# A change to a kernel

A Trainium2 kernel in raw Bass. Each change is traced through the code before it is run; then its result is given, and at the end why.

## The inputs

From the reference program:

~~~python
D_MODEL = 1024
BATCH = 1
SEQ = 256
DEPTH = 1
GRID_W = 64
CTX_LEN = 256
NA_HEADS = 8
NA_HEAD_DIM = 64
NA_WIDTH = NA_HEADS * NA_HEAD_DIM
WIN_H = 8
WIN_W = 16
NA_KEY_COLS = 2 * WIN_W
ML_HEADS = 4
ML_QK_DIM = 64
ML_V_DIM = 128
ML_QK_WIDTH = ML_HEADS * ML_QK_DIM
ML_WIDTH = ML_HEADS * ML_V_DIM
ML_CHUNK = 64
GATE_SOFTCAP = 15.0
ROPE_BASE = 10000.0
N_EXPERTS = 32
TOP_K = 4
D_EXPERT = D_MODEL
SWIGLU_ALPHA = 1.702
SWIGLU_LIMIT = 7.0
EXPERT_BLOCK = 128
NORM_EPS = 1e-6
NEG_INF = -1e30
CTX_SPLITS = (NA_WIDTH, NA_WIDTH, ML_QK_WIDTH, ML_WIDTH, 4 * ML_HEADS)
LAT_SPLITS = (NA_WIDTH, ML_QK_WIDTH, ML_WIDTH, D_MODEL, D_MODEL)
IN_SPLITS = CTX_SPLITS + LAT_SPLITS
N_CTX_COLS = 2 * NA_WIDTH + ML_QK_WIDTH + ML_WIDTH + 4 * ML_HEADS
N_IN_COLS = N_CTX_COLS + NA_WIDTH + ML_QK_WIDTH + ML_WIDTH + 2 * D_MODEL
DEPTH_2 = 2
CONV_DIM = 512
CONV_WIDTH = 3
RET_HEADS = 4
RET_HEAD_DIM = 128
RET_DIM = RET_HEADS * RET_HEAD_DIM
GLA_HEADS = 4
GLA_KEY_HEAD_DIM = 64
def setup_inputs(seed=0):
    out = dict(first_inputs(seed))
    for name, value in second_inputs(seed + 1).items():
        if name != "x":
            out[name + "_2"] = value
    return out
def setup_inputs(seed=0):
    import zlib
    import numpy as np
    out = dict(_drawn_inputs(seed))
    spreads = {}
    factors = {'g_ffn_post': 3.817, 'b_gate': 8.0, 'b_lin': 8.0, 'b_down': 8.0, 'gla_b_a_2': 3.249}
    for name, (base, spread) in spreads.items():
        noise = np.random.default_rng([zlib.crc32(name.encode()), seed]).standard_normal(out[name].shape)
        drawn = base * np.exp(spread * noise) if base else spread * noise
        out[name] = __import__('jax').numpy.asarray(drawn.astype(out[name].dtype))
    for name, factor in factors.items():
        out[name] = (out[name] * factor).astype(out[name].dtype)
    return out
~~~

## The kernel

This version passes the check below. Parts that the changes do not touch are left out, as marked.

~~~python
from contextlib import ExitStack
import numpy as np
# ... lines 3 to 8 stand in the diff
ACT = mybir.ActivationFunctionType
AX = mybir.AxisListType
P = 128
D = 1024
DC = D // P
T = 256
# ... lines 15 to 29 left out
FF = 2816
FC = FF // P
RING = 6
ARENA = 23760
# ... lines 34 to 38 left out
SLAB = DC * 512
VECS1 = {}
_n = 0
for _name, _k in (("c", 8), ("c_ctx", 8), ("b_ada", 48), ("g_mix_pre", 8), ("g_mix_post", 8), ("g_ffn_pre", 8),
                  ("g_ffn_post", 8), ("g_mlstm_head", 4)):
    VECS1[_name] = (_n, _k)
    _n += _k
NV1 = _n
VECS2 = {}
_n = 0
for _name, _k in (("norm_mix_pre_2", 8), ("conv_w_2", 12), ("ret_gn_w_2", 4), ("gla_b_a_2", 2), ("gla_gn_w_2", 4),
                  ("norm_mix_post_2", 8), ("norm_ffn_pre_2", 8), ("norm_ffn_post_2", 8)):
    VECS2[_name] = (_n, _k)
    _n += _k
NV2 = _n
# ... lines 54 to 57 left out
def constants():
# ... lines 59 to 62 left out
    out["ident"] = np.eye(P, dtype=f)
# ... lines 64 to 86 left out
    for a in range(2):
        for kc in range(GRID_W):
            for q in range(GRID_W):
                if inwin[kc, q]:
                    rel[31 * a + kc - q + 15, kc, 64 * a + q] = 1.0
                else:
                    rel[62, kc, 64 * a + q] = NEG
# ... lines 94 to 105 left out
CONST_SHAPES = {"ident": P, "tri": T, "ltri": T, "maskf": P, "maskb": P, "rot16": P, "rot64": P, "cos1": T, "sin1": T,
                "iota": 64, "pick": 2, "center": P, "retmask": RH * T, "invfreq": 1}
def build(nc, A, out):
    with ExitStack() as ctx:
        def sb(name, shape, dt=F32):
            return ctx.enter_context(nc.sbuf_tensor(name, shape, dt))
# ... lines 112 to 118 stand in the diff
        ones = sb("ones", [P, T])
        xT = sb("xT", [P, DC, T])
        vT = sb("vT", [P, NV1])
        v2T = sb("v2T", [P, 2 * NV2])
        mod = sb("mod", [P, 48])
        modc = sb("modc", [P, 16])
        gains = sb("gains", [P, 2, DC])
# ... lines 126 to 132 stand in the diff
                n = int(np.prod(s))
                v = arenaA[:, at:at + n]
                if len(s) == 2:
# ... lines 136 to 140 left out
            assert at <= ARENA, at
# ... lines 142 to 148 left out
        xin = arenaA[:, 8 * 512:8 * 512 + 4096].rearrange("p (a b) -> p a b", a=4)
        at = 8 * 512 + 4096 + 1024 + 16 * 129 + 1024 + 512 + 1024
        sq = arenaA[:, at:at + 4096].rearrange("p (a b) -> p a b", a=DC)
        wml = arenaA[:, at + 4096:at + 4096 + 2 * 896].rearrange("p (a b) -> p a b", a=2)
        hml = arenaA[:, at + 4096 + 1792:at + 4096 + 1792 + 1024].rearrange("p (a b) -> p a b", a=2)
# ... lines 154 to 158 left out
        vin2 = small[:, 128:256]
        relrhs = small[:, 256:304]
        lfb = small[:, 304:320]
        keyb = small[:, 320:352].rearrange("p (a b) -> p a b", a=4)
        gt1 = small[:, 352:384].rearrange("p (a b) -> p a b", a=4)
        gt2 = small[:, 384:416].rearrange("p (a b) -> p a b", a=4)
# ... lines 165 to 173 stand in the diff
        h2T = at(0, DC, T)
        accT = at(2048, DC, T)
        h2N = at(4096, TT, D)
# ... lines 177 to 208 left out
        hT = at(0, DC, T)
# ... lines 210 to 230 left out
        wa2 = at(23056, T)
        center = at(23312, P)
        lgt = at(2048, 2, T)
# ... lines 234 to 239 stand in the diff
        v2c = sb("v2c", [P, NV2])
        V2 = lambda n: v2c[:, VECS2[n][0]:VECS2[n][0] + VECS2[n][1]]
        outN = at(4096, TT, D)
        slabs2 = [(n, ("w_in_2", 8, C2[n], w)) for n, w in (
# ... lines 244 to 246 left out
        slabs2 += [(f"br{x}", (f"w_branch_{x}_2", 4, 0, 1024)) for x in "abc"]
        slabs2 += [(f"out{i}", ("w_out_2", 8, 512 * i, 512)) for i in range(2)]
        for i in range(6):
            w = min(512, FF - 512 * i)
# ... lines 251 to 259 stand in the diff
            groups2 += [("act", n, f"{n}_{i}") for i in range(k)]
        for x in "abc":
            groups2 += [("act", f"g{x}{i // 2}", f"gate{x}_{i}") for i in range(4)]
        for x in "abc":
            groups2 += [("dve", f"br{x}", f"br{x}_{i}") for i in range(4)]
        groups2 += [("act", f"out{i // 2}", f"out_{i}") for i in range(4)]
        for i in range(6):
            groups2 += [("act", f"fg{i}", f"fg_{2 * i + k}") for k in range(2 if i < 5 else 1)]
            groups2 += [("dve", f"fu{i}", f"fu_{2 * i + k}") for k in range(2 if i < 5 else 1)]
        groups2 += [("none", f"fd{i}", f"fd_{i}") for i in range(len(DOWN))]
        G2 = {n: k for k, (_, _, n) in enumerate(groups2)}
        NG2 = len(groups2)
        NACT2 = sum(b == "act" for b, _, _ in groups2)
        NDVE2 = sum(b == "dve" for b, _, _ in groups2)
        def emptied2(g, L):
# ... lines 275 to 280 stand in the diff
        c_const, c_pos, c_sin, c_rot, c_rope, c_conv = [sem(n) for n in ("c_const", "c_pos", "c_sin", "c_rot", "c_rope", "c_conv")]
        c_wa2, c_lg, c_abs, c_exp, c_ln, c_cum = [sem(n) for n in ("c_wa2", "c_lg", "c_abs", "c_exp", "c_ln", "c_cum")]
        r_s, r_p, r_o, r_oc, r_c, r_cc = [sem(n) for n in ("r_s", "r_p", "r_o", "r_oc", "r_c", "r_cc")]
# ... lines 284 to 289 stand in the diff
        n_sq = sem("n_sq")
        n_sum = sem("n_sum")
        n_par = sem("n_par")
# ... lines 293 to 316 left out
        moe_in = [sem(f"moe_in{i}") for i in range(RING)]
# ... lines 318 to 334 left out
        moe_add = sem("moe_add")
        consts_in = sem("consts_in")
        x_in = sem("x_in")
# ... lines 338 to 343 stand in the diff
        vecs_turned = sem("vecs_turned")
        x_turned = sem("x_turned")
# ... lines 346 to 393 left out
        w_in = A["w_in"][0].rearrange("(c p) n -> p c n", p=P)
        w_ada = A["w_ada"][0].rearrange("(c p) n -> p c n", p=P)
        slabs = [(f"ada{i}", w_ada[:, :, 512 * i:512 * i + 512]) for i in range(4)]
        slabs += [("na_k", w_in[:, :, C_NAK:C_NAV]), ("na_v", w_in[:, :, C_NAV:C_MLK]),
# ... lines 398 to 400 left out
                  ("rel0", A["rel"][:, 0:4096]), ("rel1", A["rel"][:, 4096:8192]),
# ... lines 402 to 404 left out
        slabs += [("b_na", A["w_branch_na"][0].rearrange("(c p) n -> p c n", p=P)),
                  ("b_ml", A["w_branch_ml"][0].rearrange("(c p) n -> p c n", p=P))]
        w_out = A["w_out"][0].rearrange("(c p) n -> p c n", p=P)
        slabs += [(f"out{i}", w_out[:, :, 512 * i:512 * i + 512]) for i in range(2)]
        S1 = {n: k for k, (n, _) in enumerate(slabs)}
        N1 = len(slabs)
        assert N1 % RING == 0
        def slab_view(n, c):
            words = int(np.prod(slabs[n][1].shape[1:]))
            v = ring[:, (n % RING) * SLAB:(n % RING) * SLAB + words]
# ... lines 415 to 424 left out
        G1 = {n: k for k, (_, n) in enumerate(groups)}
        def emptied(g):
            by = groups[g][0]
            return (lin_act if by == "act" else lin_dve), sum(b == by for b, _ in groups[:g + 1])
        def freed(n):
# ... lines 430 to 438 left out
            return lin_done, max(g for nm, g in G1.items() if nm.startswith(name)) + 1
        def slot(j):
            return ring[:, j * SLAB:(j + 1) * SLAB].rearrange("p (c n) -> p c n", c=DC)
        two = lambda b: b.rearrange("p (a b) -> p a b", a=2)
# ... lines 443 to 445 left out
        def _(sp):
            for t in range(2):
# ... lines 448 to 453 stand in the diff
                sp.dma_start(dst, src).then_inc(slab_in[n % RING], 16)
            def expert_slab(e, j):
                w = A[("w_gate", "w_lin", "w_down")[j // 2]][0]
                src = w[e, :, 512 * (j % 2):512 * (j % 2) + 512] if isinstance(e, int) else \
                    w[bass.DynSlice(e, 1), :, 512 * (j % 2):512 * (j % 2) + 512].rearrange("a k n -> (a k) n")
                sp.dma_start(slot(j), src.rearrange("(c p) n -> p c n", p=P)).then_inc(moe_in[j], 16)
            for j in range(RING):
                sp.wait_ge(*freed(N1 - RING + j))
                expert_slab(0, j)
            with sp.Fori(1, E) as e:
                for j in range(RING):
                    sp.wait_ge(moe_used, e * RING + (j - RING + 1))
                    expert_slab(e, j)
            sp.wait_ge(npass_set, 1)
            npass = sp.value_load(npass_sb[0:1, 0:1], min_val=1, max_val=MAXPASS)
            with sp.If(npass > 1):
                with sp.Fori(1, npass) as p:
                    with sp.Fori(0, E) as e:
# ... lines 472 to 489 stand in the diff
            sp.wait_ge(out_done, 16 * TT)
        @block.scalar
        def _(act):
# ... lines 493 to 497 left out
            for n in FIRST:
                act.dma_start(K[n][:, :], A[n]).then_inc(first_in, 16)
            for name, (r, k) in VECS1.items():
                src = A[name]
                src = src if len(src.shape) == 1 else src.rearrange("a b -> (a b)")
                act.dma_start(vin[r:r + k, :], src.rearrange("(a b) -> a b", b=P)).then_inc(vec_in, 16)
            for L in range(2):
# ... lines 505 to 517 stand in the diff
                act.wait_ge(ada_rows, i + 1)
                if i:
                    act.wait_ge(lin_done, G1[f"ada{i - 1}"] + 1)
                act.activation(adaRow[i], bank[G1[f"ada{i}"] % 4][:, :], ACT.Copy).then_inc(ada_copied, 1)
            for c in range(DC):
# ... lines 523 to 528 stand in the diff
            act.activation(rstd, bank[6][:, :], ACT.Copy).then_inc(par_copied, 1)
            act.wait_ge(ms_done, 1)
            act.activation(colA[:, 0:4], colA[:, 0:4], ACT.Sqrt).then_inc(root_done, 1)
# ... lines 532 to 538 left out
            def empty(name, dst, func=ACT.Copy, scale=1.0, src=None):
# ... lines 540 to 542 left out
                act.activation(dst, src(b) if src else b, func, scale=scale).then_inc(lin_act, 1)
# ... lines 544 to 553 left out
            for m in range(2):
                empty(f"na_q{m}", naQ[:, 2 * m:2 * m + 2, :], scale=NA_D ** -0.5, src=two)
            empty("ml_q0", mlQ[:, :, :], scale=ML_D ** -0.5, src=two)
            for m in range(2):
                empty(f"ml_o{m}", mlO[:, 2 * m:2 * m + 2, :], ACT.Sigmoid, src=two)
# ... lines 559 to 564 left out
            for i in range(2 * NA_H):
# ... lines 566 to 573 left out
                if i < 8:
# ... lines 575 to 577 left out
                    dst = (gNA if i < 4 else gML)[:, 2 * (i % 4):2 * (i % 4) + 2, :]
                    empty(name, dst, ACT.Sigmoid, src=two)
# ... lines 580 to 582 left out
                act.activation(PT[:, :, qt * P:(qt + 1) * P], bank[6][:, :].rearrange("p (a b) -> p a b", a=4),
                               ACT.Copy).then_inc(na_pts, 1)
# ... lines 585 to 604 left out
            def norm(k, src, before=None):
                for c in (0, 4):
                    if before is not None:
                        act.wait_ge(x_done, before + c + 4)
                    act.activation(sq2[:, c:c + 4, :], src[:, c:c + 4, :], ACT.Square).then_inc(n_sq, 1)
                act.wait_ge(n_par, k + 1)
                act.activation(nrow, bank[6][:, 0:T], ACT.Copy).then_inc(n_parc, 1)
# ... lines 612 to 619 left out
            act.dma_start(posi.bitcast(I32), A["positions_2"][0].partition_broadcast(P)).then_inc(pos_in, 16)
            for dst, src in moe_loads:
                act.dma_start(dst, src).then_inc(moe_const, 16)
# ... lines 623 to 636 left out
            for g in range(4):
                act.wait_ge(h2_turned, g + 1)
                act.activation(h2N[:, g // 2, (g % 2) * 512:(g % 2) * 512 + 512], bank[g][:, :], ACT.Copy).then_inc(h2_copied, 1)
# ... lines 640 to 645 left out
            act.activation(weightT[0:E, :], bank[6][0:E, 0:T], ACT.Copy).then_inc(rt_wts, 1)
            act.wait_ge(npass_set, 1)
            npass = act.value_load(npass_sb[0:1, 0:1], min_val=1, max_val=MAXPASS)
            def gathered(n, a):
                act.wait_ge(moe_x, n + 1)
                act.activation(xg, bank[0][:, :], ACT.Copy).then_inc(moe_xs, 1)
            def turned(n, a):
                act.wait_ge(moe_xt, n + 1)
                act.activation(xeT[:, a, :], bank[1][:, :], ACT.Copy).then_inc(moe_xts, 1)
            gathered(0, 0)
            turned(0, 0)
            with act.Fori(0, npass) as p:
                with act.Fori(0, E // 2) as j:
                    it = act.snap(p * (E // 2) + j)
                    act.wait_ge(moe_swt, it + 1)
                    act.activation(selWT, bank[7][:, 0:T], ACT.Copy).then_inc(moe_swts, 1)
                    for a in range(2):
# ... lines 663 to 667 left out
                        act.activation(aT, bank[2][:, :], ACT.Copy).then_inc(moe_ats, 1)
# ... lines 669 to 676 left out
            act.dma_start(retmask, A["retmask"].rearrange("p (a b) -> p a b", a=RH)).then_inc(c_const, 16)
            act.dma_start(center, A["center"]).then_inc(c_const, 16)
            with act.Fori(0, 2) as L:
                act.wait_ge(n_row, L * 4 + 3)
                norm(L * 4 + 3, xT, L * (2 * DC) + DC)
                def empty(name, dst, func=ACT.Copy, scale=1.0, src=None):
                    act.wait_ge(*made2(name, L))
                    b = bank[G2[name] % 4][:, :]
                    act.activation(dst, src(b) if src else b, func, scale=scale).then_inc(c_act, 1)
                for i in range(2):
                    empty(f"cu_{i}", convU[:, 2 * i:2 * i + 2, :], src=two)
                for i in range(2):
                    empty(f"cb_{i}", convB[:, 2 * i:2 * i + 2, :], src=two)
                for i in range(2):
                    empty(f"cc_{i}", convC[:, 2 * i:2 * i + 2, :], src=two)
                for i in range(2):
                    empty(f"rq_{i}", retQ[:, 2 * i:2 * i + 2, :], src=two)
                for i in range(2):
                    empty(f"rk_{i}", retK[:, 2 * i:2 * i + 2, :], src=two)
                for i in range(2):
                    empty(f"rv_{i}", retV[:, i, :])
                for i in range(2):
                    empty(f"rg_{i}", retG[:, 2 * i:2 * i + 2, :], ACT.Silu, src=two)
                empty("gq_0", glaQ, scale=GD ** -0.5, src=two)
                empty("gk_0", glaK, src=two)
                for i in range(2):
                    empty(f"gv_{i}", glaV[:, i, :])
                for i in range(2):
                    empty(f"gr_{i}", glaR[:, 2 * i:2 * i + 2, :], ACT.Silu, src=two)
# ... lines 706 to 712 left out
                def gate_group(k):
# ... lines 714 to 716 left out
                    empty(f"gate{x}_{i}", gates[x][:, 2 * i:2 * i + 2, :], ACT.Sigmoid, src=two)
                act.wait_ge(c_cum, L + 1)
                for h in range(RH):
# ... lines 720 to 722 left out
                    act.activation(headY[:, h, :], bank[6][:, 0:T], ACT.Copy).then_inc(r_oc, 1)
                    act.wait_ge(r_c, L * 4 + (h + 1))
                    act.activation(headY[:, h, :], bank[7][:, 0:T], ACT.Copy)
# ... lines 726 to 728 left out
                for m in range(2):
# ... lines 730 to 737 left out
                    for hh in range(2):
# ... lines 739 to 741 left out
                            act.wait_ge(h_y, L * 2 + 1)
                        act.wait_ge(r_o, L * 8 + (5 + h))
                        act.activation(headY[:, h, :], bank[6][:, 0:T], ACT.Copy)
# ... lines 745 to 750 stand in the diff
                act.wait_ge(c_act, L * NACT2 + (sum(b == "act" for b, _, _ in groups2[:G2["out_3"] + 1])))
# ... lines 752 to 761 stand in the diff
                ins.then_inc(fin_t, 1)
                act.wait_ge(fin_t, L + 1)
                norm(L * 4 + 6, ffT)
        @block.tensor
        def _(pe):
            def slab(name):
                n = S1[name]
                pe.wait_ge(slab_in[n % RING], 16 * (n // RING + 1))
                return slab_view(n, slabs[n][1].shape[1])
            def open_bank(name):
                g = G1[name]
                if g < 4:
                    pe.wait_ge(x_copied, 2 * DC)
                else:
# ... lines 776 to 783 stand in the diff
                if c >= 4:
                    pe.wait_ge(x_copied, 2 * (c - 4) + 2)
# ... lines 786 to 791 stand in the diff
                for c in range(DC):
                    r = 32 * (c % 4)
                    last = pe.matmul(b[r:r + 32, :], scol[:, c, :], w[:, c, :], start=(c < 4), stop=(c >= 4), skip_group_check=True)
# ... lines 795 to 808 left out
            pe.wait_ge(v2_copied, 1)
            for c in range(DC):
                r = 32 * (c % 4)
                last = pe.matmul(bank[6][r:r + 32, :], ones[:, 0:32], sq[:, c, :], start=(c < 4), stop=(c >= 4), skip_group_check=True)
# ... lines 813 to 818 left out
            for t in range(4):
                last = pe.matmul(bank[5][:, t * P:(t + 1) * P], colA[:, t:t + 1].to_broadcast([P, P]), K["ident"][:, :],
                                 start=True, stop=True)
            last.then_inc(rstd_row, 1)
            def feat(name, w, m, half, rhs, dst, kc=DC, base=0):
                for c in range(kc):
                    last = pe.matmul(dst, w[:, c, base + m * P:base + (m + 1) * P], rhs(c), start=(c == 0), stop=(c == kc - 1))
# ... lines 826 to 830 left out
            for nm, tiles in (("na_k", 4), ("na_v", 4), ("ml_k", 2), ("ml_v", 4)):
                w = slab(nm)
                for m in range(tiles):
                    b = open_bank(f"{nm}{m}")
                    if nm in ("na_k", "ml_k"):
                        last = feat(nm, w, m, 0, both, b[:, :])
# ... lines 837 to 846 left out
            def pair(name, w, i, rhs, kc=DC):
# ... lines 848 to 864 left out
            for dr in range(2):
                own = K["tri"][:, 0:128] if dr == 0 else K["ltri"][:, 128:256]
                for k, tt in enumerate(order[dr]):
                    dst = bank[6][:, 8 * tt + 4 * dr:8 * tt + 4 * dr + 4]
# ... lines 869 to 996 left out
            def norm(k, n0):
                for c in range(DC):
# ... lines 999 to 1001 left out
                    last = pe.matmul(bank[6][r:r + 32, 0:T], ones[:, 0:32], sq2[:, c, :], start=(c < 4), stop=(c >= 4),
                                     skip_group_check=True)
# ... lines 1004 to 1049 left out
            def gather(n, a):
                for t in range(TT):
                    for k in range(2):
                        last = pe.matmul(bank[0][k * SLOTS:(k + 1) * SLOTS, :], selS[:, a, t, :], h2N[:, t, k * 512:(k + 1) * 512],
                                         start=(t == 0), stop=(t == TT - 1), skip_group_check=True)
                last.then_inc(moe_x, 1)
            def turn(n):
                pe.wait_ge(moe_xs, n + 1)
                for q in range(4):
                    last = pe.transpose(bank[1][:, q * P:(q + 1) * P], xg[:, q * P:(q + 1) * P], K["ident"][:, :])
                last.then_inc(moe_xt, 1)
            def products(n, w, b, lhsT, bias):
                for k in range(2):
                    pe.wait_ge(moe_in[2 * w + k], n * 16 + 16)
                if bias is not None:
                    for k in range(2):
                        pe.matmul(bank[b][k * SLOTS:(k + 1) * SLOTS, :], bias, braw[0:E, w, k * 512:(k + 1) * 512],
                                  start=True, stop=False, skip_group_check=True)
                for c in range(DC):
                    for k in range(2):
                        last = pe.matmul(bank[b][k * SLOTS:(k + 1) * SLOTS, :], lhsT(c), slot(2 * w + k)[:, c, :],
                                         start=(c == 0 and bias is None), stop=(c == DC - 1), skip_group_check=True)
# ... lines 1072 to 1077 left out
            with pe.Fori(0, npass) as p:
                with pe.Fori(0, E // 2) as j:
                    it = pe.snap(p * (E // 2) + j)
                    pe.wait_ge(moe_sel, it + 2)
                    for t in range(TT):
                        last = pe.transpose(bank[7][:, t * P:(t + 1) * P], selW[:, t, :], K["ident"][:, :])
                    last.then_inc(moe_swt, 1)
                    for a in range(2):
# ... lines 1086 to 1091 left out
                        for q in range(4):
                            last = pe.transpose(bank[2][:, q * P:(q + 1) * P], ea[:, q * P:(q + 1) * P], K["ident"][:, :])
# ... lines 1094 to 1108 left out
                        last.then_inc(moe_sc, 1)
            pe.matmul(bank[5][:, 0:1], K["ident"][:, :], ones[:, 0:1], start=True, stop=True).then_inc(c_lin, NG2)
            pe.wait_ge(moe_add, npass * (4 * E // 2) + 4)
# ... lines 1112 to 1121 stand in the diff
                        pe.wait_ge(*emptied2(g - 4, L))
                    return bank[g % 4]
                def pair2(w, name, i, rhs, kc=DC):
                    b = open2(name)
                    for j in range(2):
                        last = feat(name, w, 2 * i + j, j, rhs, b[:, j * T:(j + 1) * T], kc)
                    last.then_inc(c_lin, 1)
                def rows2(w, name, t):
                    b = open2(name)
                    for c in range(DC):
                        last = pe.matmul(b[:, :], hT[:, c, t * P:(t + 1) * P], w[:, c, :], start=(c == 0), stop=(c == DC - 1))
                    last.then_inc(c_lin, 1)
                norm(L * 4 + 3, (L * 4 + 3) * DC)
                pe.wait_ge(c_h, L * (2 * DC) + DC)
                lat2 = lambda c: hT[:, c, :]
                for nm in ("cu", "cb", "cc", "rq", "rk"):
                    w = slab2(nm)
                    for i in range(2):
                        pair2(w, f"{nm}_{i}", i, lat2)
                w = slab2("rv")
                rows2(w, "rv_0", 0)
                pe.wait_ge(*emptied2(G2["rk_1"], L))
# ... lines 1144 to 1149 left out
                w = slab2("rg")
                for i in range(2):
                    pair2(w, f"rg_{i}", i, lat2)
                for nm in ("gq", "gk"):
                    pair2(slab2(nm), f"{nm}_0", 0, lat2)
                w = slab2("gv")
                for t in range(2):
                    rows2(w, f"gv_{t}", t)
                w = slab2("gr")
                for i in range(2):
                    pair2(w, f"gr_{i}", i, lat2)
                w = slab2("ga")
                b = open2("ga_0")
                for c in range(DC):
                    last = pe.matmul(b[0:GR, 0:T], w[:, c, :], hT[:, c, :], start=(c == 0), stop=(c == DC - 1))
                last.then_inc(c_lin, 1)
                pe.wait_ge(*emptied2(G2["ga_0"], L))
# ... lines 1167 to 1172 left out
                def gate_group(k):
                    x, i = order[k]
                    pair2(slab2(f"g{x}{i // 2}"), f"gate{x}_{i}", i % 2, lat2)
# ... lines 1176 to 1210 left out
                def head_rows(k):
                    pe.wait_ge(h_col, L * 2 + (k + 1))
                    for h in range(4):
                        for t in range(TT):
                            last = pe.matmul(bank[4 + h // 2][:, (h % 2) * T + t * P:(h % 2) * T + (t + 1) * P],
                                             hcol[:, 2 * h + t:2 * h + t + 1].to_broadcast([P, P]), K["ident"][:, :],
# ... lines 1217 to 1221 left out
                for m in range(2):
                    for b in range(4):
# ... lines 1224 to 1234 left out
                        for hh in range(2):
                            s = 64 * hh
                            last = pe.matmul(bank[4 + hh][r:r + 64, col:col + w], glaEk[s:s + 64, k % 2, :], glaEq[s:s + 64, k % 2, 0:w],
                                             start=True, stop=True, skip_group_check=True)
# ... lines 1239 to 1252 left out
                for x, y in (("a", yA), ("b", yB), ("c", yC)):
                    w = slab2(f"br{x}")
                    for i in range(4):
                        pair2(w, f"br{x}_{i}", i, lambda c, y=y: y[:, c, :], 4)
                pe.wait_ge(c_dve, L * NDVE2 + 12)
                for i in range(4):
# ... lines 1259 to 1277 stand in the diff
            for g in range(4):
                for k in range(4):
                    c = 4 * (g % 2) + k
                    last = pe.transpose(bank[g][:, k * P:(k + 1) * P], xT[:, c, (g // 2) * P:(g // 2 + 1) * P], K["ident"][:, :])
                last.then_inc(fin_t, 1)
        @block.vector
        def _(dve):
# ... lines 1285 to 1293 left out
            vcol = lambda n: vT[:, VECS1[n][0]:VECS1[n][0] + VECS1[n][1]]
            dve.tensor_tensor(scol[:, :, 0], vT[:, 0:8], stage[:, 0:8], ALU.mult)
            dve.tensor_tensor(scol[:, :, 1], vT[:, 8:16], stage[:, 8:16], ALU.mult).then_inc(silu_done, 1)
            for c in range(DC):
                dve.wait_ge(x_turned, c + 1)
                dve.tensor_copy(xT[:, c, :], bank[c % 4][:, 0:T]).then_inc(x_copied, 1)
                dve.tensor_copy(hAll[:, c, T:512], bank[c % 4][:, T:512]).then_inc(x_copied, 1)
            ba = VECS1["b_ada"][0]
# ... lines 1302 to 1321 left out
            for c in range(DC):
                dve.tensor_tensor(hAll[:, c, 0:T], xT[:, c, :], bank[5][:, 0:T], ALU.mult)
# ... lines 1324 to 1386 left out
            for h in range(ML_H):
# ... lines 1388 to 1414 left out
                for dr in range(2):
                    i = 2 * h + dr
                    dve.wait_ge(ml_o, i + 1)
                    for qt in range(2):
                        dst = hml[:, qt, h * P:(h + 1) * P]
# ... lines 1420 to 1430 left out
                for qt in range(2):
                    dst = hml[:, qt, h * P:(h + 1) * P]
# ... lines 1433 to 1438 left out
            for h in range(ML_H):
                for qt in range(2):
                    dst = hml[:, qt, h * P:(h + 1) * P]
# ... lines 1442 to 1460 left out
            row = bank[7][:, 0:T]
            def residual(src):
                for k in (0, 4):
# ... lines 1464 to 1467 left out
                    dve.tensor_tensor(xT[:, k:k + 4, :], xT[:, k:k + 4, :], tmpx[:, k:k + 4, :], ALU.add).then_inc(x_done, 4)
# ... lines 1469 to 1486 left out
            for c in range(DC):
                dve.tensor_tensor(tmpx[:, c, :], xT[:, c, :], row, ALU.mult).then_inc(n_xn, 1)
# ... lines 1489 to 1528 left out
            for g in range(4):
                dve.wait_ge(acc_ps, g + 1)
                dve.tensor_copy(accT[:, 2 * g:2 * g + 2, :], two(bank[g][:, :])).then_inc(moe_add, 1)
# ... lines 1532 to 1536 left out
            with dve.Fori(0, npass) as p:
                with dve.Fori(0, E // 2) as j:
# ... lines 1539 to 1549 left out
                        ins = dve.tensor_copy(expertSel[0:E, a, :], K["ident"][0:E, bass.DynSlice(e2 + a, 1)].to_broadcast([E, SLOTS]))
# ... lines 1551 to 1563 left out
                    for g in range(4):
                        dve.wait_ge(moe_sc, it * 4 + (g + 1))
                        dve.tensor_tensor(accT[:, 2 * g:2 * g + 2, :], accT[:, 2 * g:2 * g + 2, :],
                                          two(bank[6 + g % 2][:, :]), ALU.add).then_inc(moe_add, 1)
# ... lines 1568 to 1571 left out
            with dve.Fori(0, 2) as L:
# ... lines 1573 to 1577 left out
                def residual(src, n):
                    for k in (0, 4):
# ... lines 1580 to 1583 left out
                        dve.tensor_tensor(xT[:, k:k + 4, :], xT[:, k:k + 4, :], tmpx[:, k:k + 4, :], ALU.add).then_inc(x_done, 4)
# ... lines 1585 to 1588 left out
                for c in range(DC):
                    dve.scalar_tensor_tensor(out=hT[:, c, :], in0=xT[:, c, :], scalar=V2("norm_mix_pre_2")[:, c:c + 1], in1=row,
                                             op0=ALU.mult, op1=ALU.mult).then_inc(c_h, 1)
                dve.wait_ge(*emptied2(G2["cc_1"], L))
# ... lines 1593 to 1632 left out
                def heads(k, y, gain, gate_):
# ... lines 1634 to 1638 left out
                    for m in range(2):
                        link(dve.tensor_tensor(headY[:, 2 * m:2 * m + 2, :], headY[:, 2 * m:2 * m + 2, :], two(bank[4 + m][:, :]), ALU.mult))
# ... lines 1641 to 1644 left out
                heads(0, yB, V2("ret_gn_w_2"), retG)
                for m in range(2):
# ... lines 1647 to 1653 left out
                    for hh in range(2):
                        if m:
                            dve.wait_ge(r_o, L * 8 + (5 + hh))
                        for b in range(4):
# ... lines 1658 to 1660 left out
                            c0 = 64 * (b % 2)
                            ins = dve.tensor_tensor(glaP[r:r + 64, hh, col:col + w], bank[4 + hh][r:r + 64, col:col + w],
                                                    K["tri"][r:r + 64, c0:c0 + w], ALU.mult)
                        ins.then_inc(l_p, 1)
                heads(1, yC, V2("gla_gn_w_2"), glaR)
                for x, g_ in (("a", gateA), ("b", gateB), ("c", gateC)):
                    for i in range(4):
                        g = G2[f"br{x}_{i}"]
                        dve.wait_ge(*made2(f"br{x}_{i}", L))
                        mg = mergedC[:, 2 * i:2 * i + 2, :]
                        gg = g_[:, 2 * i:2 * i + 2, :]
                        if x == "a":
                            if i == 0:
                                dve.wait_ge(*emptied2(G2["gatec_3"], L))
                            dve.tensor_tensor(mg, two(bank[g % 4][:, :]), gg, ALU.mult).then_inc(c_dve, 1)
                        else:
                            link(dve.tensor_tensor(gg, two(bank[g % 4][:, :]), gg, ALU.mult))
                            dve.tensor_tensor(mg, mg, gg, ALU.add).then_inc(c_dve, 1)
                link(dve.tensor_copy(gpost[:, :], V2("norm_mix_post_2")))
                norm(L * 4 + 4)
                residual(mixC, 0)
# ... lines 1682 to 1694 stand in the diff
                assert steps[0] == LINKS, steps[0]
            for g in range(4):
                dve.wait_ge(fin_t, 2 + g + 1)
                dve.tensor_copy(outN[:, g // 2, (g % 2) * 512:(g % 2 + 1) * 512], bank[g][:, :]).then_inc(fin_c, 1)
        @block.gpsimd
        def _(pool):
            pool.wait_ge(ones_set, 1)
            src = A["rpb"][0].rearrange("h r d -> d h r")
            with nc.allow_non_contiguous_dma(reason="a small table turned"):
# ... lines 1704 to 1707 left out
                pool.dma_start(bg[:, :], A["b_mlstm_gates"][0].rearrange("a b -> (a b)").partition_broadcast(P)).then_inc(bg_in, 16)
            pool.wait_ge(x_done, 2 * DC)
            for L in range(2):
# ... lines 1711 to 1716 stand in the diff
    from concourse.bass_utils import run_bass_kernel_spmd as _run
    nc = _bacc.Bacc("TRN2", target_bir_lowering=False, num_devices=1)
    arrays, aps = {}, {}
    for name, a in list(inputs.items()) + list(constants().items()):
        a = _np.ascontiguousarray(a)
        arrays[f"in_{name}"] = a
        aps[name] = nc.dram_tensor(f"in_{name}", a.shape, mybir.dt.from_np(a.dtype), kind="ExternalInput").ap()
# ... lines 1724 to 1727 left out
~~~

## The check

Each version is built for the chip and then run in the instruction-level simulator with its race detector on. The run must end, and the outputs must be finite and agree with the reference within bounds. A version can fail by a data race, a semaphore race, a deadlock, NaN or inf, wrong values, a read of memory that it has not written, or a refusal by the build. The simulator fills memory that was never written with NaN and refuses most reads of bytes that still belong to an earlier tile. The race detector takes semaphore waits and drains, with what follows from them, as order. Queue order serves between TensorE's matmuls and transposes, except in the row-tile case below; on another engine it does not order a compute instruction's write after an earlier compute instruction's read, whatever the distance. It also counts as data races, when nothing orders them, two engines on one PSUM bank and 32-partition quadrant, reads included; two matmuls from different row tiles of one tiling mode into one bank and quadrant; and two Pool instructions in which different Q7 cores both read or both write the same 16 partitions, the cores being counted from each operand's start partition. A wait on an engine's compute instruction covers its earlier compute instructions. Most reads of SBUF or PSUM bytes last written under another tensor's name are refused, padding included.

## Change 1, to the kernel above

~~~diff
--- before.py
+++ after.py
@@ -3,6 +3,7 @@
 import concourse.bass as bass
 from concourse import mybir
 F32 = mybir.dt.float32
+F32R = mybir.dt.float32r
 I32 = mybir.dt.int32
 U32 = mybir.dt.uint32
 ALU = mybir.AluOpType
@@ -112,7 +113,9 @@
         def sem(name):
             return ctx.enter_context(nc.semaphore(name))
         bank = [ctx.enter_context(nc.psum_tensor(f"bank{i}", [P, 512], F32)) for i in range(8)]
+        ring_at = -(-nc.sbuf_base // 32) * 32
         ring = sb("ring", [P, RING * SLAB])
+        ringR = nc.alloc_sbuf_tensor_at("ring_rounded", [P, RING * SLAB], F32R, offset=ring_at)
         K = {n: sb("k_" + n, [P, w]) for n, w in CONST_SHAPES.items() if n not in ("retmask", "center", "cos1", "sin1")}
         cossin = sb("cossin", [P, 2 * T])
         K["cos1"], K["sin1"] = cossin[:, 0:T], cossin[:, T:2 * T]
@@ -126,7 +129,9 @@
         stage = sb("stage", [P, 64])
         colA = sb("colA", [P, 8])
         scol = sb("scol", [P, DC, 32])
+        arena_at = -(-nc.sbuf_base // 32) * 32
         arenaA = sb("arenaA", [P, ARENA])
+        arenaR = nc.alloc_sbuf_tensor_at("arena_rounded", [P, ARENA], F32R, offset=arena_at)
         def carve(*shapes):
             at, got = 0, []
             for s in shapes:
@@ -165,9 +170,9 @@
         bg = small[:, 416:432]
         lsg = small[:, 432:464].rearrange("p (a b) -> p a b", a=4)
         nst = small[:, 464:560]
-        def at(off, *shape):
+        def at(off, *shape, buf=arenaA):
             n = int(np.prod(shape))
-            v = arenaA[:, off:off + n]
+            v = buf[:, off:off + n]
             if len(shape) == 2:
                 v = v.rearrange("p (a b) -> p a b", a=shape[0])
             return v
@@ -234,6 +239,10 @@
         lab = at(2560, 2, T)
         lln = at(3072, 2, T)
         fT = at(4096, FC, T)
+        fLo = at(11776, FC, T)
+        hLo = at(17936, DC, T)
+        fH, fL = at(4096, FC, T, buf=arenaR), at(11776, FC, T, buf=arenaR)
+        hH, hL = at(0, DC, T, buf=arenaR), at(17936, DC, T, buf=arenaR)
         fS = at(9728, 4, 512)
         ffT = at(2048, DC, T)
         posi, posf, ang, kf = [at(11792 + 256 * k, T) for k in range(4)]
@@ -251,9 +260,14 @@
             slabs2 += [(f"fg{i}", ("w_ffn_gate_2", 8, 512 * i, w)), (f"fu{i}", ("w_ffn_up_2", 8, 512 * i, w))]
         DOWN = [(0, 4)] + [(4 + 3 * k, 3) for k in range(6)]
         slabs2 += [(f"fd{i}", ("w_ffn_down_2", k, c0 * P, 1024)) for i, (c0, k) in enumerate(DOWN)]
-        N2 = len(slabs2)
-        assert N2 % RING == 0
-        S2 = {n: k for k, (n, _) in enumerate(slabs2)}
+        load2 = dict(slabs2)
+        SPLIT = [n for n, _ in slabs2 if n.startswith(("fg", "fu", "fd"))]
+        slots2 = []
+        for n, _ in slabs2:
+            slots2 += [n, n + "_hi"] if n in SPLIT else [n]
+        slots2 += [None] * (-len(slots2) % RING)
+        N2 = len(slots2)
+        S2 = {n: k for k, n in enumerate(slots2) if n}
         groups2 = []
         for n, k in (("cu", 2), ("cb", 2), ("cc", 2), ("rq", 2), ("rk", 2), ("rv", 2), ("rg", 2), ("gq", 1), ("gk", 1),
                      ("gv", 2), ("gr", 2), ("ga", 1)):
@@ -275,6 +289,20 @@
             by = groups2[g][0]
             n = sum(b == by for b, _, _ in groups2[:g + 1])
             return (c_act, L * NACT2 + n) if by == "act" else (c_dve, L * NDVE2 + n)
+        def cleared2(n, L):
+            k = n - RING
+            while slots2[k % N2] is None:
+                k -= RING
+            g = max(g for g, (_, s, _) in enumerate(groups2) if s == slots2[k % N2].removesuffix("_hi"))
+            return c_lin, L * NG2 + (g + 1 + (NG2 if k >= 0 else 0))
+        def loaded2(name, L):
+            n = S2[name]
+            mine = [k for k in range(n % RING, N2, RING) if slots2[k] in load2]
+            return slab_in[n % RING], L * (16 * len(mine)) + 16 * (N1 // RING + mine.index(n) + 1)
+        def place2(name, buf=ring):
+            _, chunks, _, w = load2[name.removesuffix("_hi")]
+            at0 = (S2[name] % RING) * SLAB
+            return buf[:, at0:at0 + chunks * w].rearrange("p (c n) -> p c n", c=chunks)
         def made2(name, L):
             return c_lin, L * NG2 + (NG2 + G2[name] + 1)
         c_lin, c_act, c_dve, c_h, c_chain = [sem(n) for n in ("c_lin", "c_act", "c_dve", "c_h", "c_chain")]
@@ -284,6 +312,9 @@
         h_sum, h_ms, h_root, h_col, h_row, h_y = [sem(n) for n in ("h_sum", "h_ms", "h_root", "h_col", "h_row", "h_y")]
         l_e, l_q, l_s, l_p = [sem(n) for n in ("l_e", "l_q", "l_s", "l_p")]
         fin_t, fin_c = sem("fin_t"), sem("fin_c")
+        w_hi, w_lo, f_hi, f_lo = [sem(n) for n in ("w_hi", "w_lo", "f_hi", "f_lo")]
+        NSPLIT = len(SPLIT)
+        NHID = FC // 2
         pos_in = sem("pos_in")
         vecs2_turned = sem("vecs2_turned")
         v2_copied = sem("v2_copied")
@@ -338,6 +369,7 @@
         first_in = sem("first_in")
         FIRST = ("ident", "pick")
         vec_in = sem("vec_in")
+        vec2_in = sem("vec2_in")
         slab_in = [sem(f"slab_in{i}") for i in range(RING)]
         out_done = sem("out_done")
         ones_set = sem("ones_set")
@@ -448,6 +480,8 @@
                 sp.dma_start(xin[:, t, :], A["x"][0, t * P:(t + 1) * P, :]).then_inc(x_in, 16)
                 sp.dma_start(xin[:, 2 + t, :], A["ctx"][0, t * P:(t + 1) * P, :]).then_inc(x_in, 16)
             for n, (name, src) in enumerate(slabs):
+                if n == 1:
+                    sp.wait_ge(vec_in, 16 * len(VECS1))
                 if n >= RING:
                     sp.wait_ge(*freed(n - RING))
                 dst = slab_view(n, src.shape[1]) if len(src.shape) == 3 else ring[:, (n % RING) * SLAB:][:, 0:4096]
@@ -472,18 +506,15 @@
                         for j in range(RING):
                             sp.wait_ge(moe_used, p * (E * RING) + e * RING + (j - RING + 1))
                             expert_slab(e, j)
-            def layer_slab(L, n):
-                name, (arr, chunks, at0, w) = slabs2[n]
-                a = A[arr][bass.DynSlice(L, 1)].rearrange("a k n -> (a k) n")
-                src = a[at0:at0 + chunks * P, :] if arr == "w_ffn_down_2" else a[:, at0:at0 + w]
-                dst = ring[:, (n % RING) * SLAB:(n % RING) * SLAB + chunks * w].rearrange("p (c n) -> p c n", c=chunks)
-                sp.dma_start(dst, src.rearrange("(c p) n -> p c n", p=P)).then_inc(slab_in[n % RING], 16)
             with sp.Fori(0, 2) as L:
-                for n in range(N2):
-                    before = slabs2[(n - RING) % N2][0]
-                    g = max(k for k, (_, s, _) in enumerate(groups2) if s == before)
-                    sp.wait_ge(c_lin, L * NG2 + (g + 1 + (NG2 if n >= RING else 0)))
-                    layer_slab(L, n)
+                for n, name in enumerate(slots2):
+                    if name not in load2:
+                        continue
+                    arr, chunks, at0, w = load2[name]
+                    sp.wait_ge(*cleared2(n, L))
+                    a = A[arr][bass.DynSlice(L, 1)].rearrange("a k n -> (a k) n")
+                    src = a[at0:at0 + chunks * P, :] if arr == "w_ffn_down_2" else a[:, at0:at0 + w]
+                    sp.dma_start(place2(name), src.rearrange("(c p) n -> p c n", p=P)).then_inc(slab_in[n % RING], 16)
             sp.wait_ge(fin_c, 4)
             for t in range(TT):
                 sp.dma_start(out[0, t * P:(t + 1) * P, :], outN[:, t, :]).then_inc(out_done, 16)
@@ -505,13 +536,11 @@
                 for name, (r, k) in VECS2.items():
                     src = A[name][L]
                     src = src if len(src.shape) == 1 else src.rearrange("a b -> (a b)")
-                    act.dma_start(vin2[L * NV2 + r:L * NV2 + r + k, :], src.rearrange("(a b) -> a b", b=P)).then_inc(vec_in, 16)
+                    act.dma_start(vin2[L * NV2 + r:L * NV2 + r + k, :], src.rearrange("(a b) -> a b", b=P)).then_inc(vec2_in, 16)
             for n in K:
                 if n not in FIRST:
                     act.dma_start(K[n][:, :], A[n]).then_inc(consts_in, 16)
             act.wait_ge(vecs_turned, 1)
-            act.wait_ge(vecs2_turned, 1)
-            act.activation(v2T[:, :], bank[6][:, 0:2 * NV2], ACT.Copy).then_inc(v2_copied, 1)
             link(act.activation(vT[:, :], bank[7][:, 0:NV1], ACT.Copy))
             act.activation(stage[:, 0:16], vT[:, 0:16], ACT.Sigmoid).then_inc(sig_c, 1)
             def ada_copy(i):
@@ -523,6 +552,8 @@
                 act.wait_ge(x_copied, 2 * c + 2)
                 act.activation(sq[:, c, 0:T], xT[:, c, :], ACT.Square)
                 act.activation(sq[:, c, T:512], hAll[:, c, T:512], ACT.Square).then_inc(sq_done, 1)
+            act.wait_ge(vecs2_turned, 1)
+            act.activation(v2T[:, :], bank[6][:, 0:2 * NV2], ACT.Copy).then_inc(v2_copied, 1)
             for i in range(4):
                 ada_copy(i)
             act.wait_ge(par_done, 1)
@@ -745,6 +776,15 @@
                         act.activation(headSq[:, h, :], bank[6][:, 0:T], ACT.Square).then_inc(r_oc, 1)
                 act.wait_ge(h_ms, L * 2 + 2)
                 act.activation(hcol, hcol, ACT.Sqrt).then_inc(h_root, 1)
+                def rounded(k):
+                    name = SPLIT[k]
+                    act.wait_ge(*loaded2(name, L))
+                    act.wait_ge(*cleared2(S2[name + "_hi"], L))
+                    n = place2(name).shape[1]
+                    for a, b in ((0, n // 2), (n // 2, n)):
+                        act.activation(place2(name + "_hi", ringR)[:, a:b, :], place2(name)[:, a:b, :], ACT.Copy).then_inc(w_hi, 1)
+                rounded(0)
+                rounded(1)
                 for i in range(4):
                     empty(f"out_{i}", mixC[:, 2 * i:2 * i + 2, :], src=two)
                 act.wait_ge(c_dve, L * NDVE2 + 12)
@@ -752,10 +792,23 @@
                 norm(L * 4 + 4, mixC)
                 act.wait_ge(n_row, L * 4 + 5)
                 norm(L * 4 + 5, xT, L * (2 * DC) + 2 * DC)
+                for c in range(DC):
+                    act.wait_ge(c_h, L * (2 * DC) + (DC + c + 1))
+                    act.activation(hH[:, c, :], hLo[:, c, :], ACT.Copy).then_inc(f_hi, 1)
+                def hidden(i):
+                    act.wait_ge(*emptied2(G2[f"fu_{i}"], L))
+                    act.activation(fH[:, 2 * i:2 * i + 2, :], fLo[:, 2 * i:2 * i + 2, :], ACT.Copy).then_inc(f_hi, 1)
                 for i in range(11):
                     if i >= 4:
                         act.wait_ge(*emptied2(G2[f"fu_{i - 4}"], L))
                     empty(f"fg_{i}", fS[:, i % 4, :], ACT.Silu)
+                    rounded(i + 2)
+                    if i >= 2:
+                        hidden(i - 2)
+                hidden(9)
+                hidden(10)
+                for k in range(13, NSPLIT):
+                    rounded(k)
                 act.wait_ge(*made2("fd_6", L))
                 for i in range(4):
                     ins = act.activation(ffT[:, 2 * i:2 * i + 2, :], two(bank[i][:, :]), ACT.Copy)
@@ -776,8 +829,7 @@
                     pe.wait_ge(*emptied(g - 4))
                 return bank[g % 4]
             pe.wait_ge(first_in, 16 * len(FIRST))
-            pe.wait_ge(vec_in, 16 * (len(VECS1) + 2 * len(VECS2)))
-            pe.transpose(bank[6][:, 0:2 * NV2], vin2[0:2 * NV2, :], K["ident"][0:2 * NV2, 0:2 * NV2]).then_inc(vecs2_turned, 1)
+            pe.wait_ge(vec_in, 16 * len(VECS1))
             pe.transpose(bank[7][:, 0:NV1], vin[0:NV1, :], K["ident"][0:NV1, 0:NV1]).then_inc(vecs_turned, 1)
             pe.wait_ge(x_in, 64)
             for c in range(DC):
@@ -786,6 +838,8 @@
                 for t in range(4):
                     last = pe.transpose(bank[c % 4][:, t * P:(t + 1) * P], xin[:, t, c * P:(c + 1) * P], K["ident"][:, :])
                 last.then_inc(x_turned, 1)
+            pe.wait_ge(vec2_in, 16 * 2 * len(VECS2))
+            pe.transpose(bank[6][:, 0:2 * NV2], vin2[0:2 * NV2, :], K["ident"][0:2 * NV2, 0:2 * NV2]).then_inc(vecs2_turned, 1)
             def ada(i):
                 w = slab(f"ada{i}")
                 b = open_bank(f"ada{i}")
@@ -1112,10 +1166,8 @@
             norm(2, 2 * DC)
             with pe.Fori(0, 2) as L:
                 def slab2(name):
-                    n = S2[name]
-                    _, (arr, chunks, _, w) = slabs2[n]
-                    pe.wait_ge(slab_in[n % RING], L * (16 * (N2 // RING)) + 16 * ((N1 + n) // RING + 1))
-                    return ring[:, (n % RING) * SLAB:(n % RING) * SLAB + chunks * w].rearrange("p (c n) -> p c n", c=chunks)
+                    pe.wait_ge(*loaded2(name, L))
+                    return place2(name)
                 def open2(name):
                     g = G2[name]
                     if g >= 4:
@@ -1259,19 +1311,42 @@
                     pair2(slab2(f"out{i // 2}"), f"out_{i}", i % 2, lambda c: mergedC[:, c, :])
                 norm(L * 4 + 4, (L * 4 + 4) * DC)
                 norm(L * 4 + 5, (L * 4 + 5) * DC)
-                pe.wait_ge(c_h, L * (2 * DC) + 2 * DC)
+                def split2(name):
+                    pe.wait_ge(w_hi, L * (2 * NSPLIT) + 2 * SPLIT.index(name) + 2)
+                    return place2(name + "_hi", ringR), place2(name, ringR)
+                def rest2(name):
+                    pe.wait_ge(w_lo, L * (2 * NSPLIT) + 2 * SPLIT.index(name) + 2)
+                pe.wait_ge(f_hi, L * (DC + NHID) + DC)
                 for i in range(6):
                     for nm in ("fg", "fu"):
-                        w = slab2(f"{nm}{i}")
+                        wH, wL = split2(f"{nm}{i}")
                         for k in range(2 if i < 5 else 1):
-                            pair2(w, f"{nm}_{2 * i + k}", k, lat2)
-                pe.wait_ge(c_dve, L * NDVE2 + NDVE2)
+                            b = open2(f"{nm}_{2 * i + k}")
+                            for part, (w, h) in enumerate(((wH, hH), (wH, hL), (wL, hH))):
+                                if part == 1 and i == 0 and nm == "fg" and k == 0:
+                                    pe.wait_ge(f_lo, L * (2 + NHID) + 2)
+                                if part == 2 and k == 0:
+                                    rest2(f"{nm}{i}")
+                                for j in range(2):
+                                    m = 2 * k + j
+                                    for c in range(DC):
+                                        last = pe.matmul(b[:, j * T:(j + 1) * T], w[:, c, m * P:(m + 1) * P], h[:, c, :],
+                                                         start=(part == 0 and c == 0 and j == 0), stop=(part == 2 and c == DC - 1),
+                                                         skip_group_check=True)
+                            last.then_inc(c_lin, 1)
+                pe.wait_ge(*emptied2(G2["fu_10"], L))
+                pe.wait_ge(*emptied2(G2["fg_10"], L))
                 for i, (c0, kc) in enumerate(DOWN):
-                    w = slab2(f"fd{i}")
-                    for k in range(kc):
-                        for m in range(DC):
-                            last = pe.matmul(bank[m // 2][:, (m % 2) * T:(m % 2 + 1) * T], w[:, k, m * P:(m + 1) * P], fT[:, c0 + k, :],
-                                             start=(c0 + k == 0 and m % 2 == 0), stop=(c0 + k == FC - 1), skip_group_check=True)
+                    wH, wL = split2(f"fd{i}")
+                    pe.wait_ge(f_lo, L * (2 + NHID) + 2 + (c0 + kc + 1) // 2)
+                    for part, (w, h) in enumerate(((wH, fH), (wH, fL), (wL, fH))):
+                        if part == 2:
+                            rest2(f"fd{i}")
+                        for k in range(kc):
+                            for m in range(DC):
+                                last = pe.matmul(bank[m // 2][:, (m % 2) * T:(m % 2 + 1) * T], w[:, k, m * P:(m + 1) * P],
+                                                 h[:, c0 + k, :], start=(part == 0 and c0 + k == 0 and m % 2 == 0),
+                                                 stop=(part == 2 and c0 + k == FC - 1), skip_group_check=True)
                     last.then_inc(c_lin, 1)
                 norm(L * 4 + 6, (L * 4 + 6) * DC)
             pe.wait_ge(x_done, 6 * DC)
@@ -1682,13 +1757,25 @@
                 norm(L * 4 + 5)
                 dve.wait_ge(x_done, L * (2 * DC) + 3 * DC)
                 for c in range(DC):
-                    dve.scalar_tensor_tensor(out=hT[:, c, :], in0=xT[:, c, :], scalar=V2("norm_ffn_pre_2")[:, c:c + 1], in1=row,
+                    dve.scalar_tensor_tensor(out=hLo[:, c, :], in0=xT[:, c, :], scalar=V2("norm_ffn_pre_2")[:, c:c + 1], in1=row,
                                              op0=ALU.mult, op1=ALU.mult).then_inc(c_h, 1)
+                for k in (0, 4):
+                    dve.wait_ge(f_hi, L * (DC + NHID) + (k + 4))
+                    dve.tensor_tensor(hL[:, k:k + 4, :], hLo[:, k:k + 4, :], hH[:, k:k + 4, :].bitcast(F32), ALU.subtract)\
+                        .then_inc(f_lo, 1)
+                def hidden_rest(i):
+                    dve.wait_ge(f_hi, L * (DC + NHID) + (DC + i + 1))
+                    c = slice(2 * i, 2 * i + 2)
+                    dve.tensor_tensor(fL[:, c, :], fLo[:, c, :], fH[:, c, :].bitcast(F32), ALU.subtract).then_inc(f_lo, 1)
                 for i in range(11):
                     g = G2[f"fu_{i}"]
                     dve.wait_ge(*made2(f"fu_{i}", L))
                     dve.wait_ge(*emptied2(G2[f"fg_{i}"], L))
-                    dve.tensor_tensor(fT[:, 2 * i:2 * i + 2, :], two(bank[g % 4][:, :]), two(fS[:, i % 4, :]), ALU.mult).then_inc(c_dve, 1)
+                    dve.tensor_tensor(fLo[:, 2 * i:2 * i + 2, :], two(bank[g % 4][:, :]), two(fS[:, i % 4, :]), ALU.mult).then_inc(c_dve, 1)
+                    if i >= 2:
+                        hidden_rest(i - 2)
+                hidden_rest(9)
+                hidden_rest(10)
                 link(dve.tensor_copy(gpost[:, :], V2("norm_ffn_post_2")))
                 norm(L * 4 + 6)
                 residual(ffT, 0)
@@ -1711,6 +1798,13 @@
                 if L:
                     pool.wait_ge(c_lg, L)
                 pool.dma_start(wa2[0:GR, :], A["gla_w_a2_2"][L]).then_inc(c_wa2, 16)
+            with pool.Fori(0, 2) as L:
+                for k, name in enumerate(SPLIT):
+                    w, hi = place2(name), place2(name + "_hi", ringR).bitcast(F32)
+                    n = w.shape[1]
+                    for h, (a, b) in enumerate(((0, n // 2), (n // 2, n))):
+                        pool.wait_ge(w_hi, L * (2 * NSPLIT) + (2 * k + h + 1))
+                        pool.tensor_tensor(place2(name, ringR)[:, a:b, :], w[:, a:b, :], hi[:, a:b, :], ALU.subtract).then_inc(w_lo, 1)
 def kernel(**inputs):
     import numpy as _np
     import concourse.bacc as _bacc
~~~

### Trace

1. Hunks in order.
   - Adds the dtype `F32R`.
   - Adds aliases `ringR` and `arenaR` over `ring` and `arenaA`.
   - `at` takes `buf`.
   - New views (word ranges): `fLo`/`fL` 11776–17408, `hLo`/`hL` 17936–19984, `fH` 4096–9728, `hH` 0–2048.
   - `slots2` replaces `slabs2` for placement. New helpers are `cleared2`, `loaded2` and `place2`.
   - New semaphores: `w_hi`, `w_lo`, `f_hi`, `f_lo`, `vec2_in`.
   - SP waits `vec_in` at slab 1, and its layer loop is rewritten.
   - ACT moves the `v2T` copy later, and adds `rounded`, the `hH` copies and `hidden`.
   - PE moves the `vin2` transpose, and runs the FFN as three products.
   - DVE writes `hLo`, `hL`, `fLo` and `fL`. Pool writes the low weights.

2. Aliases and names. `ring_at = -(-nc.sbuf_base // 32) * 32` is taken immediately before `ring`, and the same is done for `arenaA`. If the allocator pads to 32 bytes, as that line assumes, the aliases coincide.
   Which name last wrote each byte that is read?
   - The DMA writes `place2(name)` under `ring`. ACT and Pool read it under `ring`.
   - The `_hi` half is written under `ringR` and read by Pool and PE under `ringR`.
   - The low half is written by Pool under `ringR` and read by PE through `place2(name, ringR)`.
   - `hLo` and `fLo` are written and read under `arenaA`. `hH`, `fH`, `hL` and `fL` are written and read under `arenaR`.
   - `hH[...].bitcast(F32)` keeps the tensor.
   No crossed name appears.

3. Slot arithmetic. The names before the FFN are 12 plus 6 gate slabs, 3 branches and 2 outs, 23 in all. `SPLIT` has 12 + 7 = 19 names. 23 + 38 = 61, padded by five `None` to N2 = 66. Entry k of `SPLIT` sits at 23 + 2k and its `_hi` at 24 + 2k, so raw slabs use odd slots and rounded ones even slots.
   - `loaded2`: slot 1 is loaded at n = 1, 7, 13, 19, 25, 31, 37, 43, 49, 55, ten loads. Slot 0 is loaded at 0, 6, 12, 18, four loads. The formula takes `len(mine)` per slot, so its total per L equals the DMA increments. Only one load per slot is in flight, since each waits on `cleared2`.

4. `cleared2` at the wrap.
   - n = 0: k = −6, index 60, `fd6_hi`.
   - n = 1: index 61 is `None`, so k = −11, index 55, `fd4`, the true last tenant of slot 1.
   - n = 5: 65 is `None`, then 59, `fd6`.
   With k < 0 the value is L·NG2 + g + 1. At L = 0 the line `.then_inc(c_lin, NG2)` has already met it. At L = 1 it waits for the real fd group.
   For a middle trip, n = 29 (`fu1`) has k = 23, so it waits for `fg_1`, the last user of `fg0`. Its `_hi`, n = 30, waits for the same group.

5. Could ACT's `rounded` deadlock with PE? `rounded(0)` needs `fg0` loaded (k = 17, a gate slab) and group `bra_3` (k = 18). `rounded(1)` needs `brb_3` and `brc_3`. The branch groups depend on DVE evacuations and gates already emptied by ACT, not on `out_*`, so this ends.
   Loop:
   - i = 0, entry 2: k = 21, 22, outs done.
   - i = 1, entry 3: needs `fg_1`, which `empty("fg_1")` has just seen.
   - i = 2, entry 4: k = 25, needs `fu_1`, which PE issues before `fg_2`.
   - i = 3, entry 5: needs `fg_3`.
   - i = 4, entry 6: needs `fu_3`, before `fg_4`.
   - i = 9, entry 11: k = 39, needs `fg_9`.
   - i = 10, entry 12 (`fd0`, n = 47): k = 41, needs `fu_9`.
   PE's `fg_4` needs entry 4 and `fu_10` needs entry 11, both rounded earlier. After the loop, entries 13 and 14 need `fg_10` and `fu_10`. Entry 15 (n = 53) needs `fd_0`, which needs only hidden pairs 0 and 1. Every demand points backwards.

6. DVE against ACT. At i, `hidden_rest(i-2)` waits `f_hi` = 8 + i − 1, raised by `hidden(i-2)` in ACT's trip i. That trip needs `fu_{i-4}` emptied, `fu_{i-2}` emptied and `rounded(i+2)`. DVE has already passed those trips. Its last calls, 9 and 10, match ACT's. `f_hi` gains 8 + 11 = 19 per L and `f_lo` gains 2 + 11 = 13, matching `DC + NHID` and `2 + NHID`.

7. fd waits on `f_lo`. `(c0+kc+1)//2` gives 2 for chunks 0–3, 4 for 4–6 and 11 for 19–21, each enough. `fH` is covered too, since each `f_lo` increment follows its `f_hi`.

8. Pool in place. For n = 3 the halves are (0,1) and (1,3). Pool waits 2k + h + 1 on `w_hi`, raised after ACT has read that half, so overwriting it is ordered. The raw data's arrival reaches Pool through ACT's `loaded2` wait. PE waits `w_hi` 2k + 2 and `w_lo` 2k + 2, and the next writer waits on PE's `c_lin`. All operands are SBUF from partition 0, so each Q7 core keeps its own 16 partitions and PSUM is not touched. Pool's own loop starts after `pool.wait_ge(c_lg, 1)`, which the L = 0 mixer raises ahead of its FFN.

9. Activations in place. DVE writes `hLo` (`c_h`), ACT copies to `hH` (`f_hi`), and DVE writes `hL` after `f_hi` reaches k + 4. This orders DVE's own read after write as well. `fLo` follows the same route through `c_dve`. `hH` overwrites `hT` only after ACT has seen the out groups, behind all of PE's `hT` reads. Before `hLo`, `dve.wait_ge(x_done, ... 3*DC)` covers the residual.

10. PSUM. In the fg/fu groups only part 0, c = 0, j = 0 has `start`. In the Trainium skill's PSUM account such a matmul clears the bits of the whole bank in the written quadrants, so j = 1 overwrites first and adds afterwards. The fd groups do likewise with `m % 2 == 0`. The removed wait on all of `c_dve` is replaced by waits on `fu_10` (DVE) and `fg_10` (ACT). Each covers that engine's earlier evacuations, so all four banks are free.

11. Setup. Eight `VECS1` DMAs raise `vec_in` to 128, and both SP and PE wait for 128. The sixteen others raise `vec2_in` to 256, and PE waits for 256. SP's pause at slab 1 needs only DMAs that ACT issues early. The transpose into bank 6 follows the x transposes. ACT waits `vecs2_turned` after its squares, and PE waits `v2_copied` before writing bank 6 again. ACT needs `x_copied`, which PE's x work feeds before that transpose. No cycle.

12. Legality and values. Both matmul operands are F32R with N = 256 and fp32 output in one bank. All F32R bytes come from instructions with F32R output. hi·hi + hi·lo + lo·hi drops only lo·lo, which is small.

13. Does a persistent arena tenant lie in 11776–17408 or 17936–19984? `posi` and its neighbours at 11792 are setup scratch on the printed lines. `wa2` at 23056 and `center` at 23312 are clear. The offsets of `retmask`, `sq2`, `tmpx` and `nrow` are in left-out lines. The gap 17408–17936 looks like room kept for one of them, but that cannot be confirmed. The total semaphore count is likewise unseen, with five added.

14. Weighing: no printed line gives a fault. The riskiest new access is Pool's in-place overwrite of the raw slab. It is closed by `pool.wait_ge(w_hi, ...)` before it and `rest2` after it. The remaining risk is an unseen arena tenant or a builder rule on the alias. The version should pass.

Verdict before the run: it passes the check (chance of passing: 75 in 100).

### Result

The version passed the check.

## Why change 1 passed

A near version read memory that it had not written, or went out of bounds:

~~~text
RuntimeError: Attempt to read data for sbuf tensor ring (id: 6) accessed memory that's potentially conflicting with
  - ring_rounded_49 (line 118, 
~~~

From that version to this one:

~~~diff
--- before.py
+++ after.py
@@ -1762,10 +1762,10 @@
                 for k in (0, 4):
                     dve.wait_ge(f_hi, L * (DC + NHID) + (k + 4))
-                    dve.tensor_tensor(hL[:, k:k + 4, :], hLo[:, k:k + 4, :], hT[:, k:k + 4, :], ALU.subtract)\
+                    dve.tensor_tensor(hL[:, k:k + 4, :], hLo[:, k:k + 4, :], hH[:, k:k + 4, :].bitcast(F32), ALU.subtract)\
                         .then_inc(f_lo, 1)
                 def hidden_rest(i):
                     dve.wait_ge(f_hi, L * (DC + NHID) + (DC + i + 1))
                     c = slice(2 * i, 2 * i + 2)
-                    dve.tensor_tensor(fL[:, c, :], fLo[:, c, :], fT[:, c, :], ALU.subtract).then_inc(f_lo, 1)
+                    dve.tensor_tensor(fL[:, c, :], fLo[:, c, :], fH[:, c, :].bitcast(F32), ALU.subtract).then_inc(f_lo, 1)
                 for i in range(11):
                     g = G2[f"fu_{i}"]
@@ -1801,5 +1801,5 @@
             with pool.Fori(0, 2) as L:
                 for k, name in enumerate(SPLIT):
-                    w, hi = place2(name), place2(name + "_hi")
+                    w, hi = place2(name), place2(name + "_hi", ringR).bitcast(F32)
                     n = w.shape[1]
                     for h, (a, b) in enumerate(((0, n // 2), (n // 2, n))):
~~~

The change lays two names over the same bytes: `ring` with `ringR`, and `arenaA` with `arenaR`. The check's rule that most reads of bytes last written under another tensor's name are refused makes this the easiest place to break.

ACT writes each rounded slab through `place2(name + "_hi", ringR)`. Pool then needs it as plain F32 for the subtraction and takes `place2(name + "_hi", ringR).bitcast(F32)`, so dtype changes while the owning tensor stays `ringR`. DVE does the same with `hH[:, k:k + 4, :].bitcast(F32)` and `fH[:, c, :].bitcast(F32)`, which ACT wrote under `arenaR`.

The near version used `place2(name + "_hi")`, whose default is `buf=ring`, and the arena views `hT` and `fT`. Its message names a read of `ring` conflicting with `ring_rounded_49`. The differing line that reads rounded bytes as `ring` is Pool's, so that is likely the instruction. The arena reads of that version have the same fault by the rule, but the message does not show them.

Raw data keeps its name too: DMA writes `place2(name)` and ACT and Pool read it so. Pool's result goes out and is read by PE as `place2(name, ringR)`. Order is separate: Pool waits `w_hi`, PE waits `w_hi` and `w_lo`.

On a chip. No chip run of this version is shown, and a pass in the simulator leaves that open.

The trace in hindsight. The forecast was right. Step 2 decided it: it follows writer and reader names for `_hi`, the low half, `hH` and `fH`, and says the bitcast "keeps the tensor". That was an assumption about the builder, which the pass bears out. One clause of step 5 is false: `fd_0` does not need "only hidden pairs 0 and 1", since PE also waits on `emptied2(G2["fu_10"], L)` and `emptied2(G2["fg_10"], L)` before it; both are met before ACT reaches entry 15, so the step's conclusion stands. Recounted and correct: 23 + 38 = 61 padded to 66, ten loads in slot 1 and four in slot 0, and `f_hi` 19 and `f_lo` 13 per layer. Step 14 ranks Pool's in-place overwrite as riskiest; the near run broke on naming, closed in step 2. Steps 2 (32-byte padding), 3 and 5 (order of the gate slabs), 8 (where `c_lg` is raised) and 13 (arena tenants, semaphore total) rested on guesses or left-out lines; the pass settles them for this check.

To carry over. When a change lays a second tensor of another dtype over an existing buffer, list for each read the name under which those bytes were last written, and check that a reader wanting the old dtype of bytes last written under the new alias bitcasts the new alias and does not go back to the old name.
